# A change to a kernel

A Trainium2 kernel in raw Bass for eight cores. Each change is traced through the code before it is run; then its result is given, and at the end why.

## The inputs

From the reference program:

~~~python
D_MODEL = 1024
BATCH = 1
SEQ = 512
DEPTH = 1
CHUNK = 64
D_MIX = D_MODEL
D_SSM = D_MIX // 2
SSM_GROUP = 16
N_SSM_GROUPS = D_SSM // SSM_GROUP
SSM_STATE = 64
D_CONV = D_MIX - D_SSM
CONV_WIDTH = 31
D_IN_PROJ = D_SSM + 2 * D_CONV
PEER_HEADS = 8
PEER_KEYS = 128
PEER_EXPERTS = PEER_KEYS * PEER_KEYS
PEER_TOPK = 16
PEER_DKEY = 256
PEER_HALF = PEER_DKEY // 2
PEER_BLOCK = 128
EPS = 1e-6
DT_MIN = 0.001
DT_MAX = 0.1
kernel_name = "hybrid_s5_conformer_peer_block"
~~~

The reference program's inputs, by name, type and shape, before any split over the cores:

~~~text
x: float32 [1, 512, 1024]
norm1_g: float32 [1, 1024]
w_in: float32 [1, 1024, 1536]
lam_re: float32 [1, 32, 64]
lam_im: float32 [1, 32, 64]
log_dt: float32 [1, 32]
ssm_b_re: float32 [1, 32, 64, 16]
ssm_b_im: float32 [1, 32, 64, 16]
ssm_c_re: float32 [1, 32, 16, 64]
ssm_c_im: float32 [1, 32, 16, 64]
ssm_d: float32 [1, 512]
glu_w: float32 [1, 32, 16, 16]
glu_b: float32 [1, 512]
conv_w: float32 [1, 31, 512]
conv_b: float32 [1, 512]
conv_ln_g: float32 [1, 512]
conv_ln_b: float32 [1, 512]
w_out: float32 [1, 1024, 1024]
norm2_g: float32 [1, 1024]
peer_wq: float32 [1, 1024, 2048]
peer_k1: float32 [1, 128, 128]
peer_k2: float32 [1, 128, 128]
peer_u: float32 [1, 16384, 1024]
peer_v: float32 [1, 16384, 1024]
final_g: float32 [1024]
~~~

## The kernel

This version passes the check below. Parts that the changes do not touch are left out, as marked.

~~~python
from contextlib import ExitStack
import numpy as np
import concourse.bass as bass
from concourse import mybir
F32 = mybir.dt.float32
F32R = mybir.dt.float32r
U32 = mybir.dt.uint32
ALU = mybir.AluOpType
ACT = mybir.ActivationFunctionType
AX_X = mybir.AxisListType.X
CORES = 8
P = 128
D = 1024
T = 512
OWN = T // CORES
NC = D // P
BANK = 512
GROUPS, CH, STATE = 32, 16, 64
PAIRS = GROUPS // 2
D_SSM = GROUPS * CH
SUB = P // CH
NSUB = T // SUB
OWN_SUB = OWN // SUB
# ... lines 24 to 27 left out
HALF_SUB = SUB // 2
D_CONV = D - D_SSM
CT = D_CONV // P
WIDTH = 31
XC = 96
C0 = XC - OWN - (WIDTH - 1)
HEADS, KEYS, TOPK = 8, 128, 16
HP = HEADS // 2
EXPERTS = KEYS * KEYS
EPS = 1e-6
NEG = -3.0e38
U_SLOTS, V_SLOTS = 10, 11
BATCH = 4
V_LAG = BATCH + 1
ROUTE_AFTER = 1
# ... lines 43 to 49 stand in the diff
V_D = V_CW + CT * WIDTH
NV = V_D + CT
S_LR, S_LI, S_DT, S_BR, S_BI = (PAIRS * i for i in (0, 1, 2, 3, 3 + CH))
NS = S_BI + PAIRS * CH
PW = 2 * CH
QUADS = P // PW
TWO_PI = (6.28125, 0.0019350051879882812, 3.019916050e-07)
# ... lines 57 to 64 left out
REG_C = 21600
DVE_PARTS = 4
# ... lines 67 to 73 left out
    def step(self, ins):
        ins.then_inc(self.sem, 1)
        self.n += 1
        self.eng.wait_ge(self.sem, self.n)
# ... lines 78 to 83 left out
def build(nc, vecs, ssm, wdiag_d, cblk_d, bt_d, xw_d, xc_d, xr_d, winu_d, winc_d, wout_d, wq_d, bd_d, keys_d, g2_d, gf_d, u_tab, v_tab,
          out_d):
    with ExitStack() as ctx:
        def sb(name, shape, dt=F32):
            return ctx.enter_context(nc.sbuf_tensor(name, shape, dt))
        def sem(name):
            return ctx.enter_context(nc.semaphore(name))
        def sems(text):
            return map(sem, text.split())
# ... lines 93 to 99 stand in the diff
        keyT = sb("keyT", [P, 2, KEYS])
        bd = sb("bd", [P, CT, P])
        xr = sb("xr", [P, D])
        xn = sb("xn", [P, D])
        hc = sb("hc", [P, CT, XC])
        cv = sb("cv", [P, CT, OWN])
        cv_sq = sb("cv_sq", [P, CT, OWN])
        ln_std = sb("ln_std", [P, OWN])
        rstd = sb("rstd", [P, T // P])
        rstd_c = sb("rstd_c", [P, 1])
        ss2 = sb("ss2", [P, 4])
        x2T = sb("x2T", [P, NC, OWN])
        q_sb = sb("q_sb", [P, 4 * P])
        qT = sb("qT", [P, 2, P])
        dots = sb("dots", [P, HP, TOPK])
        gact = sb("gact", [P, HP, TOPK])
        gates = sb("gates", [P, HP, TOPK])
        eid = sb("eid", [P, HP, TOPK], U32)
        gstat = sb("gstat", [P, HP, 4])
# ... lines 119 to 142 stand in the diff
        own_s = [reg_b[:, i * 1024:(i + 1) * 1024].rearrange("p (a t) -> p a t", a=PAIRS) for i in range(4)]
        u_blk = own_s[3].rearrange("p (a q) t -> p a q t", q=QUADS)
        rot_a, rot_b = reg_b[:, 6656:7168], reg_b[:, 7168:7680]
        decay = reg_b[:, 6656:7680].rearrange("p (a t) -> p a t", a=PAIRS)
        wout = reg_b.rearrange("p (k n) -> p k n", k=NC)
        g2b, gfb, junk = (reg_b[:, i * 1024:(i + 1) * 1024] for i in range(3))
        v_lhs = reg_b[:, 3072:4096].rearrange("p (s k t) -> p s k t", s=LHS_SLOTS, k=BATCH)
# ... lines 150 to 158 left out
        topi = sb("topi", [P, 2, TOPK], U32)
        seli = sb("seli", [P, TOPK], U32)
        pos_u = sb("pos_u", [P, 2, TOPK], U32)
        TAB = PAIRS * (SUB + 1)
        with nc.sbuf_tensor("parts_c", [P, REG_C], F32R) as parts_c:
            pass
        reg_c = sb("reg_c", [P, REG_C])
# ... lines 166 to 177 left out
        rev_r, rev_i = (cut(PAIRS * SUB).rearrange("p (a k) -> p a k", a=PAIRS) for _ in range(2))
        small = cut(14 * PAIRS).rearrange("p (i a) -> p i a", i=14)
        m1_flat = cut(2 * PAIRS * P)
        m1 = m1_flat.rearrange("p (r a m) -> p r a m", r=2, a=PAIRS)
        ab_flat = cut(2 * PAIRS * P)
        ab_r, ab_i = (ab_flat[:, i * PAIRS * P:(i + 1) * PAIRS * P].rearrange("p (a j h) -> p a j h", a=PAIRS, j=SUB)
# ... lines 184 to 196 left out
        wdiag = reg_a[:, 8192:8192 + WIDTH * P].rearrange("p (k m) -> p k m", k=WIDTH)
        cprod = [reg_a[:, o:o + OWN * WIDTH].rearrange("p (t k) -> p t k", t=OWN) for o in (12288, 6144, 0)]
        wq = [reg[:, o:o + 4096].rearrange("p (k n) -> p k n", k=NC)
              for reg, o in ((reg_c, 0), (reg_a, 12288), (reg_a, 4096), (reg_a, 8192))]
        wq0_lo, wq0_hi = (parts_c[:, o:o + 4096].rearrange("p (k n) -> p k n", k=NC) for o in (0, 4096))
        x2_parts = parts_c[:, 8192:8192 + NC * P].rearrange("p (k e t) -> p k e t", k=NC, e=2)
        wc_hi, wc_lo = (parts_c[:, o:o + 4096].rearrange("p (a n) -> p a n", a=CT) for o in (9216, 13312))
        yc_hi, yc_lo = (parts_c[:, o:o + CT * P].rearrange("p (a e t) -> p a e t", a=CT, e=2) for o in (17408, 17920))
        uring = reg_c[:, 0:U_SLOTS * 1024].rearrange("p (s n) -> p s n", s=U_SLOTS)
        vring = reg_c[:, U_SLOTS * 1024:(U_SLOTS + V_SLOTS) * 1024].rearrange("p (s n) -> p s n", s=V_SLOTS)
        PS = ctx.enter_context(nc.psum_tensor("PS", [P, 8, BANK], F32))
        vec_in, prm_in, xc_in, misc_in, gb_in = sems("vec_in prm_in xc_in misc_in gb_in")
# ... lines 209 to 223 stand in the diff
        rev_done, abr_done, abi_done, turn_done, far_done, pw_done, ceff_done = sems(
            "rev_done abr_done abi_done turn_done far_done pw_done ceff_done")
        u_done, u_out, nat_out, uto_done, uto_out, own_in_done, bu_done, v_read = sems(
            "u_done u_out nat_out uto_done uto_out own_in_done bu_done v_read")
        scan_done, own_done, m1_part, m1_out, ut_done, us_out, z_done, z_read, hom_done = sems(
            "scan_done own_done m1_part m1_out ut_done us_out z_done z_read hom_done")
        y_done, y_out, gate_done, gsig_done, ys_done = sems("y_done y_out gate_done gsig_done ys_done")
        xcs_done, xcsq_done, msc_done, stdc_done, rstdc_done, v_done, g_done, gs_done, h_done, ht_done, hc_done = sems(
            "xcs_done xcsq_done msc_done stdc_done rstdc_done v_done g_done gs_done h_done ht_done hc_done")
        own_used, cv_done, mean_done, cen_done, cvsq_done, var_done, lnstd_done, hn_done, yc_done = sems(
            "own_used cv_done mean_done cen_done cvsq_done var_done lnstd_done hn_done yc_done")
        wo_done, x2_done, ss2_done, std2_done, rstd2_done, x2t_done, x2t_out, xn_done = sems(
            "wo_done x2_done ss2_done std2_done rstd2_done x2t_done x2t_out xn_done")
        q_done, q_out, qt_done, qt_out, s_done, s_used, top_done, eid_done, negmax_done, exp_done = sems(
            "q_done q_out qt_done qt_out s_done s_used top_done eid_done negmax_done exp_done")
        dots_done, gelu_done, lhs_done, v_used, u_used, peer_done, fin_done, fss_done, fstd_done, y_ready = sems(
            "dots_done gelu_done lhs_done v_used u_used peer_done fin_done fss_done fstd_done y_ready")
        out_stored = sem("out_stored")
        cprod_done, cprod_act, fss_sum, fgain_done, fgain_pool, frstd_done, y_scaled = sems(
# ... lines 243 to 247 left out
        def taps_of(a):
            own = hc[:, a, C0:C0 + OWN]
            w = vec[:, V_CW + a * WIDTH:V_CW + (a + 1) * WIDTH].rearrange("p (o k) -> p o k", o=1)
            return (bass.AP(tensor=own.tensor, offset=own.offset, ap=[*own.ap, [1, WIDTH]]),
                    w.broadcast_to([P, OWN, WIDTH]))
        def outer(k, c0):
            n = k.shape[-1]
            return (k.rearrange("p a (k o) -> p a k o", o=1).broadcast_to([P, PAIRS, n, CH]),
                    prm[:, c0:c0 + PAIRS * CH].rearrange("p (a o h) -> p a o h", a=PAIRS, o=1).broadcast_to(
                        [P, PAIRS, n, CH]))
        def turn_on(tt, step, r, i, n, more, ta, tb):
            lo, hi = slice(1, more + 1), slice(n + 1, n + more + 1)
            wr, wi = (x[:, :, n:n + 1].broadcast_to([P, PAIRS, more]) for x in (r, i))
            ta, tb = (x.rearrange("p (a k) -> p a k", a=PAIRS) for x in (ta, tb))
            tt(r[:, :, hi], r[:, :, lo], wr, ALU.mult)
            tt(ta, i[:, :, lo], wi, ALU.mult)
            tt(i[:, :, hi], r[:, :, lo], wi, ALU.mult)
            step(tt(tb, i[:, :, lo], wr, ALU.mult))
            tt(r[:, :, hi], r[:, :, hi], ta, ALU.subtract)
            step(tt(i[:, :, hi], i[:, :, hi], tb, ALU.add))
        def turn_back(tt, step, half):
# ... lines 269 to 273 left out
            step(tt(re, re, im, ALU.subtract))
            tt(s_r, s_r, s, ALU.mult)
            step(tt(s_i, s_i, c, ALU.mult))
            return tt(s_r, s_r, s_i, ALU.add)
        @block.sync
        def _(sp):
            for k in range(NC):
                sp.dma_start(xw[:, k, :], xw_d[:, k, :]).then_inc(chunk_in[k], 16)
                if k == 0:
                    sp.dma_start(vec[:], vecs).then_inc(vec_in, 16)
                sp.dma_start(winu[:, k, :], winu_d[:, k, :]).then_inc(chunk_in[k] if k else w0_in, 16)
# ... lines 285 to 288 left out
            sp.dma_start(xc, xc_d).then_inc(xc_in, 16)
# ... lines 290 to 293 left out
            sp.wait_ge(u_done, 4)
# ... lines 295 to 316 left out
        def _(pool):
            pool.iota(tab["kk"], [[0, PAIRS], [1, SUB + 1]], base=0, channel_multiplier=0,
                      allow_small_or_imprecise_dtypes=True).then_inc(pool_chain, 1)
            for at, n, base, each in ((0, OWN, 1, 1), (OWN, RUN, 0, SUB), (OWN + RUN, RUNS, 0, SUB * RUN)):
                pool.iota(steps[:, at:at + n], [[each, n]], base=base, channel_multiplier=0,
                          allow_small_or_imprecise_dtypes=True).then_inc(pool_chain, 1)
            pool.memset(ident[:], 0.0).then_inc(pool_chain, 1)
# ... lines 324 to 329 stand in the diff
            pool.wait_ge(pool_chain, 6)
            pool.affine_select(out=ident[:], in_=ident[:], compare_op=ALU.not_equal, fill=1.0, base=0,
                               pattern=[[-1, P]], channel_multiplier=1).then_inc(const_ok, 1)
            pool.affine_select(out=pair_eye[:], in_=pair_eye[:], compare_op=ALU.not_equal, fill=1.0, base=0,
                               pattern=[[-1, OWN]], channel_multiplier=1).then_inc(pool_chain, 1)
            pool.wait_ge(pool_chain, 7)
            pool.affine_select(out=pair_eye[:], in_=pair_eye[:], compare_op=ALU.not_equal, fill=1.0, base=-OWN,
# ... lines 337 to 355 stand in the diff
                pool.memset(far[:, :, 0:1], one)
                ins = pool.tensor_copy(far[:, :, 1:2], turn[:, :, OWN:OWN + 1])
            step(ins)
            for n, more in ((1, 1), (2, 2), (4, RUNS - 1 - 4)):
                turn_on(tt, step, far_r, far_i, n, more, spare[:, 0:PAIRS * more], spare[:, 384:384 + PAIRS * more])
            pool.wait_ge(mag_done, 1)
# ... lines 362 to 367 left out
            for half in range(2):
                pool.wait_ge(scan_done, half + 1)
                turn_back(tt, step, half).then_inc(own_done, 1)
            pool.wait_ge(hc_done, 1)
            for a in (3, 2):
                tt(cprod[a - 1], *taps_of(a), ALU.mult).then_inc(cprod_done, 1)
# ... lines 374 to 384 stand in the diff
            for kind, n in order:
                hp, k = divmod(n, TOPK)
                if kind == "u":
                    if k % 8 == 0:
                        pool.wait_ge(eid_done, n // 8 + 1)
                    s = n_u % U_SLOTS
# ... lines 391 to 402 left out
            pool.wait_ge(fin_done, 1)
            pool.wait_ge(gb_in, 32)
            tt(junk[0:OWN, 0:BANK], xr[0:OWN, 0:BANK], gfb[0:OWN, 0:BANK], ALU.mult).then_inc(fgain_pool, 1)
        @block.scalar
        def _(act):
            act.wait_ge(warm_zero, 1)
# ... lines 409 to 422 stand in the diff
            act.activation(small[:, 0, :], prm[:, S_DT:S_DT + PAIRS], ACT.Exp).then_inc(dt_done, 1)
            for k in range(1, 3):
                window_chunk(k)
            act.wait_ge(angle_done, 1)
            act.activation(tab["mag"], tab["exps"], ACT.Exp).then_inc(trig_done, 1)
            act.activation(tab["sin"], tab["red"], ACT.Sin).then_inc(trig_done, 1)
            act.activation(tab["sinh"], tab["half"], ACT.Sin).then_inc(trig_done, 1)
# ... lines 430 to 452 stand in the diff
            for j2 in range(2):
                act.activation(
                    uT.rearrange("p a (c j i) -> p j a c i", c=OWN_SUB, j=2)[:, j2],
                    PS[:, 4 + 2 * j2, :].rearrange("p (i a c) -> p a c i", i=HALF_SUB, a=CT)[:, :, 32 - OWN_SUB:32],
                    ACT.Copy).then_inc(uto_out, 1)
            def decay_table(n):
                act.wait_ge(m1_part, nth_table(n))
                act.activation(m1[:, n // 4, (n % 4) * 4:(n % 4) * 4 + 4, :].rearrange("p a m -> p (a m)"),
                               PS[:, 6 + n % 2, :], ACT.Copy).then_inc(m1_out, 1)
            def sub_inputs(n):
                act.wait_ge(ut_done, n + 1)
                for e in range(2):
                    for j2 in range(2):
                        src = PS[e * 64:(e + 1) * 64, 6 + n % 2, :].rearrange("p (a j c) -> p a j c", a=4, j=2)
                        dst = u_sub[j2 * 64:(j2 + 1) * 64].rearrange("p (a e) c -> p a e c", e=2)
                        act.activation(dst[:, 4 * n:4 * n + 4, e, 0:PAST], src[:, :, j2, 0:PAST], ACT.Copy
# ... lines 469 to 473 left out
            act.activation(g_sig, PS[0:XC, 5, :], ACT.Sigmoid, scale=rstd_c[0:XC]).then_inc(gs_done, 1)
            act.wait_ge(ht_done, 1)
            act.activation(hc[:].rearrange("p a t -> p (a t)"), PS[:, 7, 0:CT * XC], ACT.Copy).then_inc(hc_done, 1)
            act.wait_ge(hc_done, 1)
            for k in range(WIDTH):
                ins = act.activation(cprod[0][:, :, k], hc[:, 1, C0 + k:C0 + k + OWN], ACT.Copy,
                                     scale=vec[:, V_CW + WIDTH + k:V_CW + WIDTH + k + 1])
# ... lines 481 to 484 left out
            for a in range(CT):
                act.activation(y_sig[:, a, :], PS[:, 3, a * OWN:(a + 1) * OWN], ACT.Sigmoid,
                               bias=vec[:, V_GB + a:V_GB + a + 1]).then_inc(gsig_done, 1)
            act.activation(warm[:], epsc[:], ACT.Sqrt)
            def wq_parts(lo, hi):
                for k in range(lo, hi):
                    act.wait_ge(wq0_in[k // CT], 16)
                    act.activation(wq0_hi[:, k], wq[0][:, k], ACT.Copy).then_inc(hi_done, 1)
            act.wait_ge(wout_in[1], 16)
            for n in range(2 * CT):
                h, a = divmod(n, CT)
                half = slice(h * BANK, (h + 1) * BANK)
                act.activation(wc_hi[:, a, half], wout[:, CT + a, half], ACT.Copy).then_inc(hi_done, 1)
# ... lines 498 to 502 left out
            act.activation(ln_std[:], PS[:, 7, OWN:2 * OWN], ACT.Sqrt, bias=epsc[:]).then_inc(lnstd_done, 1)
            act.wait_ge(hn_done, 1)
            for a in range(CT):
                act.activation(yc[:, a], cv[:, a, :], ACT.Silu, bias=vec[:, V_LB + a:V_LB + a + 1],
                               scale=vec[:, V_LG + a:V_LG + a + 1]).then_inc(yc_done, 1)
            act.activation(warm[:], epsc[:], ACT.Sqrt)
# ... lines 509 to 513 left out
            act.activation(ss2[:, 1:2], ss2[:, 0:1], ACT.Sqrt, bias=epsc[:], scale=1.0 / D).then_inc(std2_done, 1)
            act.wait_ge(rstd2_done, 1)
            def query(hp):
                act.wait_ge(q_done, hp + 1)
                rows = slice(0, P if hp == 0 else OWN)
                act.activation(q_sb[rows], PS[rows, hp % 2, :], ACT.Copy, scale=ss2[rows, 2:3]).then_inc(q_out, 1)
                act.wait_ge(qt_done, hp + 1)
                act.activation(qT[:].rearrange("p i n -> p (i n)"), PS[:, 2, 0:2 * P], ACT.Copy).then_inc(qt_out, 1)
            def exps(hp):
                act.wait_ge(negmax_done, hp + 1)
                act.activation(gates[:, hp, :], selv[:, hp, :], ACT.Exp, bias=gstat[:, hp, 0:1]).then_inc(exp_done, 1)
# ... lines 525 to 528 left out
            for b in range(BATCHES):
                hp, i = divmod(b, PER_HP)
                act.wait_ge(dots_done, b + 1)
                part = slice(i * BATCH, (i + 1) * BATCH)
                act.activation(gact[:, hp, part], dots[:, hp, part], ACT.Gelu).then_inc(gelu_done, 1)
                if i == ROUTE_AFTER and hp + 1 < HP:
                    exps(hp + 1)
            act.activation(warm[:], epsc[:], ACT.Sqrt)
# ... lines 537 to 543 left out
            act.activation(ss2[0:OWN, 1:2], ss2[0:OWN, 2:3], ACT.Sqrt, bias=ss2[0:OWN, 3:4], scale=1.0 / D
                           ).then_inc(fstd_done, 1)
            act.wait_ge(frstd_done, 1)
            act.wait_ge(fgain_done, 1)
            act.activation(junk[0:OWN, BANK:D], junk[0:OWN, BANK:D], ACT.Copy, scale=ss2[0:OWN, 2:3]
                           ).then_inc(y_scaled, 1)
            act.wait_ge(y_scaled, 1)
# ... lines 551 to 580 stand in the diff
                for j in range(HALF_SUB):
                    for a in range(CT):
                        for j2 in range(2):
                            rows = slice(j2 * 64 + 32, j2 * 64 + 64)
                            mm = pe.transpose(PS[:, 4 + 2 * j2, (j * CT + a) * 32:(j * CT + a + 1) * 32],
                                              u_nat[rows, j, a * P:(a + 1) * P], ident[rows, rows])
                mm.then_inc(uto_done, 1)
            def own_states():
                pe.wait_ge(u_out, 4)
# ... lines 590 to 597 left out
            def transposes(i):
# ... lines 599 to 606 left out
                for a in range(4):
                    if a == 0 and kind == "table":
                        pe.wait_ge((abr_done, abi_done)[n // 4], 1)
                    if kind == "table":
                        src = (ab_r, ab_i)[n // 4][:, (n % 4) * 4 + a].rearrange("p j h -> p (j h)")
                    else:
                        src = u_sb[:, 2 * (4 * n + a):2 * (4 * n + a) + 2].rearrange("p g j h -> p (g j h)")
                    mm = pe.transpose(bank[:, a * P:(a + 1) * P], src, ident[:])
                mm.then_inc(m1_part if kind == "table" else ut_done, 1)
            def conv_product(half, k):
                if k == 0:
                    pe.wait_ge(winc_in[1 - half], 16)
                mm = pe.matmul(PS[0:XC, 4 + half, :], xc[:, k, :], winc[:, 1 - half, k, :],
# ... lines 620 to 622 left out
            def sub_states(half):
                pe.wait_ge(us_out, 8 * (half + 1))
                pe.wait_ge(v_read, 2)
                for ri in range(2):
                    for g in range(half * GROUPS // 2, (half + 1) * GROUPS // 2):
# ... lines 628 to 631 left out
            pe.wait_ge(xcs_done, 1)
# ... lines 633 to 637 left out
            pe.wait_ge(std_done, 1)
# ... lines 639 to 674 left out
            for a in range(CT):
                mm = pe.transpose(PS[:, 7, a * XC:(a + 1) * XC], h_sb[:, a * P:(a + 1) * P], ident[0:XC, 0:XC])
# ... lines 677 to 687 left out
            def taps(lo, hi):
                for k in range(lo, hi):
# ... lines 690 to 723 left out
            def turn_x2(h):
                pe.wait_ge(x2_done, h + 1)
                for k in range(CT):
                    c = h * BANK + k * P
                    mm = pe.transpose(PS[:, 6 + h, k * OWN:(k + 1) * OWN], xr[0:OWN, c:c + P], ident[0:OWN, 0:OWN])
                mm.then_inc(x2t_done, 1)
# ... lines 730 to 736 stand in the diff
                    if h == 1 and a == 1:
                        turn_x2(0)
                mm.then_inc(wo_done, 1)
            def first_queries():
                for k in range(NC):
                    if k == TURN_AT:
                        turn_x2(1)
                    if k % CT == 0:
                        pe.wait_ge(x2t_out, k // CT + 1)
# ... lines 746 to 752 stand in the diff
                mm.then_inc(q_done, 1)
            def queries(hp):
                if hp == 0:
                    first_queries()
                    return
                pe.wait_ge(wq_in[hp], 16)
# ... lines 759 to 800 left out
        def _(dve):
            ch = Chain(dve, dve_chain)
            step = ch.step
            tt, ts, stt = dve.tensor_tensor, dve.tensor_scalar, dve.scalar_tensor_tensor
            dt, lrdt, lidt, den, fr, fi, t1, t2, nr, t3, t4, zero, nfr, nfi = (small[:, i, :] for i in range(14))
            lr, li = prm[:, S_LR:S_LR + PAIRS], prm[:, S_LI:S_LI + PAIRS]
# ... lines 807 to 819 stand in the diff
            tt(lrdt, lr, dt, ALU.mult)
            step(tt(lidt, li, dt, ALU.mult))
            dve.sem_inc(exps_done, 1)
            tt(tab["exps"], per_k(lrdt), tab["kk"], ALU.mult)
            step(tt(tab["phi"], per_k(lidt), tab["kk"], ALU.mult))
            step(ts(tab["turns"], tab["phi"], 0.15915494309189535, MAGIC, ALU.mult, ALU.add))
            step(ts(tab["turns"], tab["turns"], -MAGIC, None, ALU.add))
            step(stt(tab["red"], tab["turns"], -TWO_PI[0], tab["phi"], ALU.mult, ALU.add))
            step(stt(tab["phi"], tab["turns"], -TWO_PI[1], tab["red"], ALU.mult, ALU.add))
# ... lines 829 to 836 stand in the diff
            tt(tab["pr"], tab["mag"], tab["cos"], ALU.mult)
            step(tt(tab["pi"], tab["mag"], tab["sin"], ALU.mult))
            a_i = tab["pi"][:, :, 1]
            ts(nr, tab["pr"][:, :, 1], -1.0, None, ALU.add)
            tt(t1, lr, lr, ALU.mult)
            step(tt(t2, li, li, ALU.mult))
            step(tt(den, t1, t2, ALU.add))
# ... lines 844 to 848 left out
            tt(fr, t1, t2, ALU.add)
            step(tt(fi, t3, t4, ALU.subtract))
            tt(fr, fr, den, ALU.mult)
            step(tt(fi, fi, den, ALU.mult))
            ts(nfr, fr, -1.0, None, ALU.mult)
            step(ts(nfi, fi, -1.0, None, ALU.mult))
            for j in range(SUB):
                dve.tensor_copy(rev_r[:, :, j], tab["pr"][:, :, SUB - 1 - j])
# ... lines 857 to 875 stand in the diff
            def per_m(x):
                return x.rearrange("p (a m) -> p a m", m=1).broadcast_to([P, PAIRS, PW])
            dve.wait_ge(cb_in, 32)
# ... lines 879 to 896 stand in the diff
            dve.wait_ge(uto_out, 2)
            for q in range(QUADS):
                rows = slice(q * PW, (q + 1) * PW)
                ins = dve.tensor_copy(u_blk[rows, :, q, :], uT[rows])
            ins.then_inc(own_in_done, 1)
            tt(u_skip, uT, vec[:, V_D:V_D + CT].rearrange("p (a o) -> p a o", o=1).broadcast_to([P, CT, OWN]), ALU.mult
               ).then_inc(own_in_done, 1)
            step(tt(t8, *outer(rev_i, S_BI), ALU.mult))
            tt(ab_r, ab_r, t8, ALU.subtract).then_inc(abr_done, 1)
            def by_bank(x):
                return x.rearrange("p (b q) t -> p b q t", q=QUADS)
            for half in range(2):
# ... lines 909 to 919 left out
                tt(d_r, d_r, r_r, ALU.add)
                step(tt(d_i, d_i, r_i, ALU.subtract))
                flat_d_r, flat_r_r, flat_d_i, flat_r_i, factors = (x[:, mine].rearrange("p a t -> p (a t)")
                                                                   for x in (*own_s, decay))
                dve.tensor_tensor_scan(flat_r_r, factors, flat_d_r, 0.0, ALU.mult, ALU.add)
                dve.tensor_tensor_scan(flat_r_i, factors, flat_d_i, 0.0, ALU.mult, ALU.add).then_inc(scan_done, 1)
            tt(c_eff[:, 1], c_in[:, 0], per_m(nfi), ALU.mult)
            step(tt(c_in[:, 1], c_in[:, 1], per_m(nfr), ALU.mult))
            step(tt(c_eff[:, 1], c_eff[:, 1], c_in[:, 1], ALU.add))
            dve.sem_inc(ceff_done, 1)
            def before_own(half):
# ... lines 931 to 935 left out
                n_r, n_i = (x[:, mine].rearrange("p a (o r) -> p a o r", o=1).broadcast_to([P, HALF, RUNS, RUN])
# ... lines 937 to 942 left out
                step(dve.tensor_reduce(s_run.rearrange("p i a q -> p (i a q)"),
                                       z_prod.rearrange("p i a (q r) -> p (i a q) r", r=RUN), AX_X, ALU.add))
                tt(s_run[:, 0], s_run[:, 0], s_run[:, 1], ALU.subtract)
                step(tt(s_run[:, 2], s_run[:, 2], s_run[:, 3], ALU.add))
# ... lines 947 to 949 left out
                step(dve.tensor_reduce(s_red, s_far, AX_X, ALU.add))
                tt(s_0[:, 0, mine], s_red[:, 0], s_red[:, 1], ALU.subtract)
                step(tt(s_0[:, 1, mine], s_red[:, 2], s_red[:, 3], ALU.add))
                st_r, st_i = (s_0[:, i, mine].rearrange("p (a m) -> p a m", m=1).broadcast_to([P, HALF, PW])
# ... lines 954 to 961 left out
                tt(c_in[:, 0, mine], c_in[:, 0, mine], t_r, ALU.add)
                tt(c_in[:, 1, mine], c_in[:, 1, mine], t_i, ALU.subtract).then_inc(hom_done, 1)
# ... lines 964 to 967 left out
            stt(h_sb, PS[0:XC, 4, :], rstd_c[0:XC], g_sig, ALU.mult, ALU.mult).then_inc(h_done, 1)
# ... lines 969 to 972 left out
            step(dve.tensor_reduce(cv[:, 1, :], cprod[0], AX_X, ALU.add))
            dve.wait_ge(cprod_done, 1)
            step(dve.tensor_reduce(cv[:, 3, :], cprod[2], AX_X, ALU.add))
# ... lines 976 to 981 left out
            step(dve.tensor_reduce(cv[:, 2, :], cprod[1], AX_X, ALU.add))
            dve.wait_ge(dconv_done, 1)
            def bias(lo, hi):
                return vec[:, V_CB + lo:V_CB + hi].rearrange("p (a o) -> p a o", o=1).broadcast_to([P, hi - lo, OWN])
            tt(cv[:, 0:1], PS[:, 7, 0:OWN].rearrange("p (a t) -> p a t", a=1), bias(0, 1), ALU.add)
            tt(cv[:, 1:CT], cv[:, 1:CT], bias(1, CT), ALU.add).then_inc(cv_done, 1)
            def per_a(x):
# ... lines 989 to 995 stand in the diff
            wq_rests(0, DVE_PARTS)
            dve.wait_ge(lnstd_done, 1)
            step(dve.reciprocal(ln_std[:], ln_std[:]))
            dve.wait_ge(cvsq_done, 1)
            dve.wait_ge(cen_done, 1)
            tt(cv[:], cv[:], per_a(ln_std[:]), ALU.mult).then_inc(hn_done, 1)
            for a in range(CT):
                dve.wait_ge(yc_done, a + 1)
                twice = yc[:, a].rearrange("p (o t) -> p o t", o=1).broadcast_to([P, 2, OWN])
                step(dve.tensor_copy(yc_hi[:, a], twice))
                tt(yc_lo[:, a], twice, yc_hi[:, a].bitcast(F32), ALU.subtract).then_inc(yc_cut, 1)
            def x2t_half(h):
                gains = vec[:, V_G2 + h * CT:V_G2 + (h + 1) * CT].rearrange("p (k o) -> p k o", o=1)
                return (PS[:, 6 + h, 0:CT * OWN].rearrange("p (k t) -> p k t", k=CT),
                        gains.broadcast_to([P, CT, OWN]))
            dve.wait_ge(misc_in, 48)
            for h in range(2):
                half = slice(h * BANK, (h + 1) * BANK)
                dve.wait_ge(wo_done, h + 1)
                tt(xr[:, half], PS[:, 4 + h, :], xr[:, half], ALU.add).then_inc(x2_done, 1)
# ... lines 1016 to 1019 left out
                for k in range(CT):
                    ins = stt(x2_parts[:, h * CT + k, 1], x2t_ps[:, k], vec[:, V_G2 + h * CT + k:V_G2 + h * CT + k + 1],
                              x2_parts[:, h * CT + k, 0].bitcast(F32), ALU.mult, ALU.subtract)
# ... lines 1023 to 1034 left out
            def top8(n, values, index, src, cut):
                part = slice(8 * n, 8 * n + 8)
                rows = range(len(src))
                for j in rows:
                    ins = dve.max(values[j][:, part], src[j])
                stage(ins)
                for j in rows:
                    ins = dve.max_index(index[j][:, part], values[j][:, part], src[j])
                    if n == 0:
                        ins = dve.match_replace(cut[j], values[j][:, part], src[j], NEG)
                stage(ins)
            def experts(hp, n):
                part = slice(8 * n, 8 * n + 8)
                ts(pos_u[:, 0, part], seli[:, part], 4, None, ALU.logical_shift_right)
                stage(ts(pos_u[:, 1, part], seli[:, part], TOPK - 1, None, ALU.bitwise_and))
                stage(dve.tensor_copy(pos_f[:, :, part], pos_u[:, :, part]))
                eq8 = eq[:, :, part]
                stage(tt(eq8, pos_f[:, :, part].rearrange("p i (k o) -> p i k o", o=1).broadcast_to([P, 2, 8, TOPK]),
                         iota16[:].rearrange("p (a b j) -> p a b j", a=1, b=1).broadcast_to([P, 2, 8, TOPK]),
                         ALU.is_equal))
                stage(tt(eq8, eq8, topf.rearrange("p i (o j) -> p i o j", o=1).broadcast_to([P, 2, 8, TOPK]),
                         ALU.mult))
                stage(dve.tensor_reduce(e12[:, :, part], eq8, AX_X, ALU.add))
                stt(eid[:, hp, part], e12[:, 0, part], float(KEYS), e12[:, 1, part], ALU.mult, ALU.add
                    ).then_inc(eid_done, 1)
            def route(hp):
# ... lines 1061 to 1068 left out
                stage(tt(cand.rearrange("p (i j) -> p i j", i=TOPK),
                         topv[:, 0].rearrange("p (i j) -> p i j", j=1).broadcast_to([P, TOPK, TOPK]),
                         topv[:, 1].rearrange("p (i j) -> p i j", i=1).broadcast_to([P, TOPK, TOPK]), ALU.add))
                top8(0, [selv[:, hp]], [seli[:]], [cand], [cand_cut])
                experts(hp, 0)
                ts(gstat[:, hp, 0:1], selv[:, hp, 0:1], -1.0, None, ALU.mult)
# ... lines 1075 to 1078 left out
            def dot(hp, k):
# ... lines 1080 to 1082 left out
                ins = stt(uring[:, s, :], uring[:, s, :], 1.0, xn[:], ALU.mult, ALU.mult, accum_out=dots[:, hp, k:k + 1])
                ins.then_inc(u_used, 1)
                n_u += 1
            def normalise(hp):
                dve.wait_ge(exp_done, hp + 1)
                step(dve.tensor_reduce(gstat[:, hp, 1:2], gates[:, hp, :], AX_X, ALU.add))
                step(dve.reciprocal(gstat[:, hp, 2:3], gstat[:, hp, 1:2]))
            def weights(b):
                hp, i = divmod(b, PER_HP)
                part = slice(i * BATCH, (i + 1) * BATCH)
                dve.wait_ge(gelu_done, b + 1)
                step(stt(gates[:, hp, part], gates[:, hp, part], gstat[:, hp, 2:3], gact[:, hp, part], ALU.mult,
# ... lines 1095 to 1097 left out
                tt(v_lhs[:, b % LHS_SLOTS], pair_eye[:].rearrange("p (o t) -> p o t", o=1).broadcast_to([P, BATCH, OWN]),
                   gates[:, hp, part].rearrange("p (k o) -> p k o", o=1).broadcast_to([P, BATCH, OWN]), ALU.mult
# ... lines 1100 to 1103 left out
            stt(xn[:], xr[:], ss2[:, 2:3], g2b, ALU.mult, ALU.mult).then_inc(xn_done, 1)
# ... lines 1105 to 1116 left out
            for h in range(2):
                half = slice(h * BANK, (h + 1) * BANK)
                dve.wait_ge(peer_done, h + 1)
                tt(xr[0:OWN, half], PS[0:OWN, 4 + h, :], xr[0:OWN, half], ALU.add).then_inc(fin_done, 1)
            second = slice(BANK, D)
# ... lines 1122 to 1124 left out
            ts(ss2[0:OWN, 3:4], ss2[0:OWN, 0:1], 1.0 / D, EPS, ALU.mult, ALU.add).then_inc(fss_sum, 1)
# ... lines 1126 to 1129 left out
            ts(junk[0:OWN, 0:BANK], junk[0:OWN, 0:BANK], ss2[0:OWN, 2:3], None, ALU.mult).then_inc(y_ready, 1)
def kernel(**inputs):
# ... lines 1132 to 1135 left out
    def channels(v):
        return v.reshape(-1, P).T
# ... lines 1138 to 1152 left out
    taps[range(P), :, range(P)] = layer["conv_w"].T[:P]
    cw = layer["conv_w"].T.reshape(CT, P, WIDTH).transpose(1, 0, 2).reshape(P, -1)
# ... lines 1155 to 1157 left out
    log_dt = np.broadcast_to(layer["log_dt"][:, None], (GROUPS, STATE))
# ... lines 1159 to 1165 left out
    keys = np.stack([layer["peer_k1"].T, layer["peer_k2"].T], axis=1)
    shared = {
# ... lines 1168 to 1170 left out
        "winu": chunks(layer["w_in"][:, :D_SSM]),
# ... lines 1172 to 1175 left out
        "g2": np.broadcast_to(layer["norm2_g"], (P, D)), "gf": np.broadcast_to(a["final_g"], (P, D)),
# ... lines 1177 to 1179 left out
    padded = np.concatenate([np.zeros((T - OWN, D), np.float32), x])
    sub_order = [*range(PAST - 1, -1, -1), *range(PAST, NSUB)]
    in_maps = []
    for c in range(CORES):
        window = padded[c * OWN:c * OWN + T]
        own = {
            "xw": window.reshape(NSUB, 2, HALF_SUB, NC, P)[sub_order].transpose(4, 3, 2, 1, 0).reshape(P, NC, T),
            "xc": window[T - XC:].reshape(XC, NC, P).transpose(2, 1, 0),
            "xr": np.concatenate([window[T - OWN:]] * 2),
# ... lines 1189 to 1193 left out
    out = nc.dram_tensor("out", (OWN, D), F32, kind="ExternalOutput").ap()
    build(nc, args["vecs"], args["ssm"], args["wdiag"], args["cblk"], args["bt"], args["xw"], args["xc"], args["xr"],
          args["winu"], args["winc"], args["wout"], args["wq"], args["bd"], args["keys"], args["g2"], args["gf"], args["u_tab"], args["v_tab"], out)
    result = run_bass_kernel_spmd(nc, in_maps, core_ids=list(range(CORES)))
    return np.concatenate([r["out"] for r in result.results])[None]
~~~

## The check

Each version is built for the chip and then run in the instruction-level simulator with its race detector on. The run must end, and the outputs must be finite and agree with the reference within bounds. A version can fail by a data race, a semaphore race, a deadlock, NaN or inf, wrong values, a read of memory that it has not written, or a refusal by the build. The simulator fills memory that was never written with NaN and refuses most reads of bytes that still belong to an earlier tile.

## Change 1, to the kernel above

~~~diff
--- before.py
+++ after.py
@@ -43,7 +43,6 @@
 BATCHES = HP * TOPK // BATCH
 PER_HP = TOPK // BATCH
 LHS_SLOTS = 4
-RING = 4
 HALF = PAIRS // 2
 V_G1, V_G2, V_LG, V_LB, V_CB, V_GB = 0, 8, 16, 20, 24, 28
 V_CW = 32
@@ -93,7 +92,8 @@
         vec = sb("vec", [P, NV])
         ident = sb("ident", [P, P])
         mean_w = sb("mean_w", [P, P])
-        ones = sb("ones", [P, 1])
+        ones = sb("ones", [P, 32])
+        nth = sb("nth", [P, 1])
         epsc = sb("epsc", [P, 1])
         iota16 = sb("iota16", [P, TOPK])
         pair_eye = sb("pair_eye", [P, OWN])
@@ -119,24 +119,21 @@
         warm = sb("warm", [P, 1])
         steps = sb("steps", [P, N_MAGS])
         yc = sb("yc", [P, CT, OWN])
-        with nc.sbuf_tensor("parts", [P, 4 * 4096], F32R) as parts:
-            pass
         reg_a = sb("reg_a", [P, 4 * 4096])
         xw = reg_a[:, 0:4096].rearrange("p (k t) -> p k t", k=NC)
         winu = reg_a[:, 4096:8192].rearrange("p (k n) -> p k n", k=NC)
         winc = reg_a[:, 8192:16384].rearrange("p (h k n) -> p h k n", h=2, k=NC)
-        ring = parts[:, 12288:16384].rearrange("p (s i n) -> p s i n", s=RING, i=2)
-        x_lo, w_lo = (parts[:, o:o + 4096].rearrange("p (k n) -> p k n", k=NC) for o in (0, 4096))
+        xg = reg_a[:, 12288:16384].rearrange("p (k t) -> p k t", k=NC)
         u_sb = reg_a[:, 0:2048].rearrange("p (g j h) -> p g j h", g=GROUPS, j=4)
         u_sub = reg_a[:, 2048:4096].rearrange("p (g c) -> p g c", g=GROUPS)
         u_nat = reg_a[:, 4096:6144].rearrange("p (j n) -> p j n", j=4)
+        sq_part = reg_a[:, 4096:4096 + T]
         z_prod = reg_a[:, 4096:4096 + 4 * HALF * PAST].rearrange("p (i a c) -> p i a c", i=4, a=HALF)
         yT = reg_a[:, 2048:2304].rearrange("p (a t) -> p a t", a=CT)
         y_sig = reg_a[:, 2304:2560].rearrange("p (a t) -> p a t", a=CT)
         ys2 = reg_a[:, 2560:3072].rearrange("p (a e t) -> p a e t", a=CT, e=2)
         reg_b = sb("reg_b", [P, 8192])
         sq = reg_b[:, 0:4096].rearrange("p (k t) -> p k t", k=NC)
-        sq_sum = sq[:, 0, :]
         xc = reg_b[:, 4096:4864].rearrange("p (k t) -> p k t", k=NC)
         xc_sq = reg_b[:, 4864:5632].rearrange("p (k t) -> p k t", k=NC)
         g_sig, h_sb = reg_b[0:XC, 5632:6144], reg_b[0:XC, 6144:6656]
@@ -209,15 +206,15 @@
         chunk_in = [sem(f"chunk_in{k}") for k in range(NC)]
         w0_in = sem("w0_in")
         yc_cut, wq_lo_done, x2t_whole = sems("yc_cut wq_lo_done x2t_whole")
-        hi_done, x_lo_done, w_lo_done, chunk_used = sems("hi_done x_lo_done w_lo_done chunk_used")
+        xg_done, hi_done, w_lo_done = sems("xg_done hi_done w_lo_done")
         winc_in = [sem(f"winc_in{k}") for k in range(2)]
         wout_in = [sem(f"wout_in{k}") for k in range(2)]
         wq0_in = [sem(f"wq0_in{k}") for k in range(2)]
         wq_in = [sem(f"wq_in{k}") for k in range(HP)]
         const_ok, dve_chain, pool_chain, pool_tables = sems(
             "const_ok dve_chain pool_chain pool_tables")
-        sq_done, sq_added, ms_done, std_done, rstd_done = sems(
-            "sq_done sq_added ms_done std_done rstd_done")
+        sq_done, sq_added, sq_out, ms_done, std_done, rstd_done = sems(
+            "sq_done sq_added sq_out ms_done std_done rstd_done")
         cb_in, warm_zero, wdiag_in, dconv_done = sems("cb_in warm_zero wdiag_in dconv_done")
         dt_done, exps_done, angle_done, trig_done, mag_done = sems(
             "dt_done exps_done angle_done trig_done mag_done")
@@ -324,6 +321,7 @@
             pool.memset(pair_eye[:], 0.0).then_inc(pool_chain, 1)
             pool.memset(ones[:], 1.0).then_inc(const_ok, 1)
             pool.memset(epsc[:], EPS).then_inc(const_ok, 1)
+            pool.memset(nth[:], 1.0 / 32).then_inc(const_ok, 1)
             pool.memset(mean_w[:], 1.0 / D_CONV).then_inc(const_ok, 1)
             pool.iota(iota16[:], [[1, TOPK]], base=0, channel_multiplier=0,
                       allow_small_or_imprecise_dtypes=True).then_inc(const_ok, 1)
@@ -337,19 +335,6 @@
                                pattern=[[-1, OWN]], channel_multiplier=1).then_inc(const_ok, 1)
             chain = Chain(pool, pool_tables)
             step, tt = chain.step, pool.tensor_tensor
-            for k in range(NC):
-                pool.wait_ge(hi_done, 2 * k + 2)
-                pool.tensor_tensor(w_lo[:, k], winu[:, k, :], ring[:, k % RING, 1].bitcast(F32), ALU.subtract
-                                   ).then_inc(w_lo_done, 1)
-            pool.wait_ge(sq_done, NC)
-            for n in (4, 2):
-                step(tt(sq[:, 0:n, :], sq[:, 0:n, :], sq[:, n:2 * n, :], ALU.add))
-            tt(sq_sum, sq_sum, sq[:, 1, :], ALU.add).then_inc(sq_added, 1)
-            t8 = m1_flat[:, PAIRS * P:].rearrange("p (a k h) -> p a k h", a=PAIRS, k=SUB)
-            pool.wait_ge(rev_done, 1)
-            tt(ab_i, *outer(rev_r, S_BI), ALU.mult)
-            step(tt(t8, *outer(rev_i, S_BR), ALU.mult))
-            tt(ab_i, ab_i, t8, ALU.add).then_inc(abi_done, 1)
             pool.wait_ge(turn_done, 1)
             for near, far, turn, one in ((near_r, far_r, turn_r, 1.0), (near_i, far_i, turn_i, 0.0)):
                 pool.tensor_copy(near, turn[:, :, 0:OWN:SUB])
@@ -374,11 +359,11 @@
             for n in range(2 * CT):
                 h, a = divmod(n, CT)
                 half = slice(h * BANK, (h + 1) * BANK)
-                pool.wait_ge(hi_done, 2 * NC + n + 1)
+                pool.wait_ge(hi_done, n + 1)
                 tt(wc_lo[:, a, half], wout[:, CT + a, half], wc_hi[:, a, half].bitcast(F32), ALU.subtract
                    ).then_inc(w_lo_done, 1)
             for k in range(DVE_PARTS, NC):
-                pool.wait_ge(hi_done, 2 * NC + 2 * CT + k + 1)
+                pool.wait_ge(hi_done, 2 * CT + k + 1)
                 tt(wq0_lo[:, k], wq[0][:, k], wq0_hi[:, k].bitcast(F32), ALU.subtract).then_inc(w_lo_done, 1)
             n_u = n_v = 0
             pool.wait_ge(y_done, 1)
@@ -409,14 +394,9 @@
             act.activation(warm[:], warm[:], ACT.Exp)
             act.wait_ge(vec_in, 16)
             def window_chunk(k):
-                if k >= RING:
-                    act.wait_ge(chunk_used, k - RING + 1)
                 act.wait_ge(chunk_in[k], 32 if k else 16)
-                act.activation(ring[:, k % RING, 0], xw[:, k, :], ACT.Copy, scale=vec[:, V_G1 + k:V_G1 + k + 1]
-                               ).then_inc(hi_done, 1)
-                if k == 0:
-                    act.wait_ge(w0_in, 16)
-                act.activation(ring[:, k % RING, 1], winu[:, k, :], ACT.Copy).then_inc(hi_done, 1)
+                act.activation(xg[:, k, :], xw[:, k, :], ACT.Copy, scale=vec[:, V_G1 + k:V_G1 + k + 1]
+                               ).then_inc(xg_done, 1)
                 act.activation(sq[:, k, :], xw[:, k, :], ACT.Square).then_inc(sq_done, 1)
             window_chunk(0)
             act.wait_ge(prm_in, 16)
@@ -430,23 +410,26 @@
             for k in range(3, NC):
                 window_chunk(k)
             act.wait_ge(exps_done, 1)
+            act.wait_ge(pool_chain, 4)
             for a in range(PAIRS):
                 ins = act.activation(mags[:, a, :], steps[:], ACT.Exp, scale=small[:, 1, a:a + 1])
             ins.then_inc(mag_done, 1)
             act.wait_ge(xc_in, 16)
             act.activation(xc_sq, xc, ACT.Square).then_inc(xcsq_done, 1)
-            act.wait_ge(const_ok, 6)
+            act.wait_ge(const_ok, 7)
             act.activation(warm[:], epsc[:], ACT.Sqrt)
+            act.wait_ge(sq_added, 2)
+            act.activation(sq_part, PS[:, 7, :], ACT.Copy).then_inc(sq_out, 1)
             act.wait_ge(ms_done, 1)
-            act.activation(rstd[:], PS[:, 7, 0:T // P], ACT.Sqrt, bias=epsc[:], scale=1.0 / D).then_inc(std_done, 1)
+            act.activation(rstd[:], PS[:, 4, 0:T // P], ACT.Sqrt, bias=epsc[:], scale=1.0 / D).then_inc(std_done, 1)
             act.wait_ge(msc_done, 1)
             act.activation(rstd_c[0:XC], PS[0:XC, 6, 0:1], ACT.Sqrt, bias=epsc[0:XC], scale=1.0 / D
                            ).then_inc(stdc_done, 1)
             act.wait_ge(rstd_done, 1)
             act.wait_ge(u_done, 4)
-            for j in range(2):
+            for j in range(T // P):
                 act.activation(u_nat[:, j, :], PS[:, j, :], ACT.Copy, scale=rstd[:, j:j + 1]).then_inc(nat_out, 1)
-            for j in range(2):
+            for j in range(T // P):
                 act.activation(u_sb[:, :, j, :], PS[:, j, :].rearrange("p (g h) -> p g h", g=GROUPS), ACT.Copy,
                                scale=rstd[:, j:j + 1]).then_inc(u_out, 1)
             act.wait_ge(uto_done, 1)
@@ -551,30 +534,36 @@
             act.dma_start(out_d[:, BANK:D], junk[0:OWN, BANK:D]).then_inc(out_stored, 16)
         @block.tensor
         def _(pe):
+            def square_sums(half):
+                pe.wait_ge(const_ok, 7)
+                for q in range(4):
+                    k = half * 4 + q
+                    pe.wait_ge(sq_done, k + 1)
+                    mm = pe.matmul(PS[q * 32:(q + 1) * 32, 7, :], ones[:], sq[:, k, :], start=(half == 0),
+                                   stop=(half == 1))
+                mm.then_inc(sq_added, 1)
             for k in range(NC):
-                hi = ring[:, k % RING]
-                pe.wait_ge(hi_done, 2 * k + 2)
-                for part in range(3):
-                    if part == 1:
-                        pe.wait_ge(x_lo_done, k + 1)
-                    if part == 2:
-                        pe.wait_ge(w_lo_done, k + 1)
-                    for j in range(4):
-                        mm = pe.matmul(PS[:, j, :], (x_lo[:, k] if part == 1 else hi[:, 0])[:, j * P:(j + 1) * P],
-                                       w_lo[:, k] if part == 2 else hi[:, 1], start=(k == 0 and part == 0),
-                                       stop=(k == NC - 1 and part == 2))
-                        if k == NC - 1 and part == 2:
-                            mm.then_inc(u_done, 1)
-                if k < NC - RING:
-                    mm.then_inc(chunk_used, 1)
-            pe.wait_ge(const_ok, 6)
-            pe.wait_ge(sq_added, 1)
+                pe.wait_ge(xg_done, k + 1)
+                if k == 0:
+                    pe.wait_ge(w0_in, 16)
+                else:
+                    pe.wait_ge(chunk_in[k], 32)
+                if k == 5:
+                    square_sums(0)
+                if k == NC - 1:
+                    square_sums(1)
+                for j in range(4):
+                    mm = pe.matmul(PS[:, j, :], xg[:, k, j * P:(j + 1) * P], winu[:, k, :], start=(k == 0),
+                                   stop=(k == NC - 1))
+                    if k == NC - 1:
+                        mm.then_inc(u_done, 1)
+            pe.wait_ge(sq_out, 1)
             for j in range(T // P):
-                mm = pe.matmul(PS[:, 7, j:j + 1], sq_sum[:, j * P:(j + 1) * P], ones[:], start=True, stop=True)
+                mm = pe.matmul(PS[:, 4, j:j + 1], sq_part[:, j * P:(j + 1) * P], nth[:], start=True, stop=True)
             mm.then_inc(ms_done, 1)
             pe.wait_ge(xcsq_done, 1)
             for k in range(NC):
-                mm = pe.matmul(PS[0:XC, 6, 0:1], xc_sq[:, k, :], ones[:], start=(k == 0), stop=(k == NC - 1))
+                mm = pe.matmul(PS[0:XC, 6, 0:1], xc_sq[:, k, :], ones[:, 0:1], start=(k == 0), stop=(k == NC - 1))
             mm.then_inc(msc_done, 1)
             def own_inputs():
                 pe.wait_ge(nat_out, 4)
@@ -730,7 +719,7 @@
             for h in range(2):
                 for a in range(CT):
                     pe.wait_ge(yc_cut, a + 1)
-                    pe.wait_ge(w_lo_done, NC + h * CT + a + 1)
+                    pe.wait_ge(w_lo_done, h * CT + a + 1)
                     project(h, wc_hi[:, a], yc_hi[:, a])
                     project(h, wc_hi[:, a], yc_lo[:, a])
                     mm = project(h, wc_lo[:, a], yc_hi[:, a], stop=(a == CT - 1))
@@ -746,7 +735,7 @@
                     if k < DVE_PARTS:
                         pe.wait_ge(wq_lo_done, k + 1)
                     else:
-                        pe.wait_ge(w_lo_done, NC + 2 * CT + k - DVE_PARTS + 1)
+                        pe.wait_ge(w_lo_done, 2 * CT + k - DVE_PARTS + 1)
                     for n, w in enumerate((wq0_hi, wq0_lo)):
                         mm = pe.matmul(PS[:, 0, :], x2_parts[:, k].rearrange("p e t -> p (e t)"), w[:, k],
                                        start=(k == 0 and n == 0), stop=(k == NC - 1 and n == 1))
@@ -807,13 +796,6 @@
             def per_k(x):
                 return x.rearrange("p (a k) -> p a k", k=1).broadcast_to([P, PAIRS, SUB + 1])
             dve.memset(warm[:], 0.0).then_inc(warm_zero, 1)
-            def window_rest(k):
-                dve.wait_ge(vec_in, 16)
-                dve.wait_ge(hi_done, 2 * k + 1)
-                dve.wait_ge(sq_done, k + 1)
-                stt(x_lo[:, k], xw[:, k, :], vec[:, V_G1 + k:V_G1 + k + 1], ring[:, k % RING, 0].bitcast(F32),
-                    ALU.mult, ALU.subtract).then_inc(x_lo_done, 1)
-            window_rest(0)
             dve.wait_ge(prm_in, 16)
             dve.wait_ge(dt_done, 1)
             dve.wait_ge(pool_chain, 1)
@@ -829,8 +811,6 @@
             step(stt(tab["red"], tab["turns"], -TWO_PI[2], tab["phi"], ALU.mult, ALU.add))
             step(ts(tab["red"], tab["red"], PI_IN, -PI_IN, ALU.min, ALU.max))
             ts(tab["half"], tab["red"], 0.5, None, ALU.mult).then_inc(angle_done, 1)
-            for k in (1, 2):
-                window_rest(k)
             dve.wait_ge(trig_done, 3)
             step(tt(tab["cos"], tab["sinh"], tab["sinh"], ALU.mult))
             step(ts(tab["cos"], tab["cos"], -2.0, 1.0, ALU.mult, ALU.add))
@@ -857,19 +837,15 @@
                 ins = dve.tensor_copy(rev_i[:, :, j], tab["pi"][:, :, SUB - 1 - j])
             step(ins)
             dve.sem_inc(rev_done, 1)
-            for k in (3, 4):
-                window_rest(k)
+            dve.wait_ge(xcsq_done, 1)
+            dve.wait_ge(vec_in, 16)
+            tt(xc, xc, vec[:, V_G1:V_G1 + NC].rearrange("p (k o) -> p k o", o=1).broadcast_to([P, NC, XC]), ALU.mult
+               ).then_inc(xcs_done, 1)
             dve.tensor_copy(turn_r[:, :, 0:SUB + 1], tab["cos"])
             step(dve.tensor_copy(turn_i[:, :, 0:SUB + 1], tab["sin"]))
             for n in (8, 16, 32):
-                if n > 8:
-                    window_rest(5 if n == 16 else 6)
                 turn_on(tt, step, turn_r, turn_i, n, n, rot_a[:, 0:PAIRS * n], rot_b[:, 0:PAIRS * n])
             dve.sem_inc(turn_done, 1)
-            window_rest(7)
-            dve.wait_ge(xcsq_done, 1)
-            tt(xc, xc, vec[:, V_G1:V_G1 + NC].rearrange("p (k o) -> p k o", o=1).broadcast_to([P, NC, XC]), ALU.mult
-               ).then_inc(xcs_done, 1)
             step(dve.memset(zero, 0.0))
             step(dve.tensor_copy(decay, tab["mag"][:, :, 1:2].broadcast_to([P, PAIRS, OWN])))
             step(dve.tensor_copy(decay[:, :, 0], zero))
@@ -879,18 +855,15 @@
             tt(c_eff[:, 0], c_in[:, 0], per_m(fr), ALU.mult)
             step(tt(c_eff[:, 1], c_in[:, 1], per_m(fi), ALU.mult))
             step(tt(c_eff[:, 0], c_eff[:, 0], c_eff[:, 1], ALU.subtract))
+            t8 = m1_flat[:, PAIRS * P:].rearrange("p (a k h) -> p a k h", a=PAIRS, k=SUB)
+            tt(ab_i, *outer(rev_r, S_BI), ALU.mult)
+            step(tt(t8, *outer(rev_i, S_BR), ALU.mult))
+            tt(ab_i, ab_i, t8, ALU.add).then_inc(abi_done, 1)
             dve.wait_ge(std_done, 1)
             dve.reciprocal(rstd[:], rstd[:]).then_inc(rstd_done, 1)
-            dve.wait_ge(rstd_done, 1)
-            dve.wait_ge(u_done, 4)
-            for j in range(2, 4):
-                ts(u_nat[:, j, :], PS[:, j, :], rstd[:, j:j + 1], None, ALU.mult).then_inc(nat_out, 1)
-            for j in range(2, 4):
-                ts(u_sb[:, :, j, :], PS[:, j, :].rearrange("p (g h) -> p g h", g=GROUPS), rstd[:, j:j + 1], None, ALU.mult
-                   ).then_inc(u_out, 1)
             dve.wait_ge(stdc_done, 1)
             dve.reciprocal(rstd_c[0:XC], rstd_c[0:XC]).then_inc(rstdc_done, 1)
-            dve.wait_ge(sq_added, 1)
+            dve.wait_ge(sq_added, 2)
             step(dve.memset(u_blk, 0.0))
             t8 = m1_flat[:, 0:PAIRS * P].rearrange("p (a k h) -> p a k h", a=PAIRS, k=SUB)
             tt(ab_r, *outer(rev_r, S_BR), ALU.mult)
@@ -989,7 +962,7 @@
                 return x.rearrange("p (o t) -> p o t", o=1).broadcast_to([P, CT, OWN])
             def wq_rests(lo, hi):
                 for k in range(lo, hi):
-                    dve.wait_ge(hi_done, 2 * NC + 2 * CT + k + 1)
+                    dve.wait_ge(hi_done, 2 * CT + k + 1)
                     tt(wq0_lo[:, k], wq[0][:, k], wq0_hi[:, k].bitcast(F32), ALU.subtract).then_inc(wq_lo_done, 1)
             dve.wait_ge(mean_done, 1)
             tt(cv[:], cv[:], per_a(PS[:, 7, 0:OWN]), ALU.subtract).then_inc(cen_done, 1)
~~~

### Trace

1. Hunks in order.
 - `RING` is dropped.
 - `ones` grows to [P, 32]; `nth` [P, 1] is new.
 - `parts`, `ring`, `x_lo`, `w_lo` and `sq_sum` go; `xg` (reg_a 12288:16384) and `sq_part` (reg_a 4096:4608) come.
 - Semaphores: `x_lo_done` and `chunk_used` go; `xg_done` and `sq_out` come.
 - Pool: one memset with `const_ok` added; splits, square tree and `ab_i` removed; `hi_done` thresholds lowered by 2*NC.
 - Scalar: `window_chunk` rewritten; `pool_chain` wait added; `const_ok` 7; copy of bank 7 to `sq_part`; root from bank 4; four `u_nat` and four `u_sb` copies.
 - Tensor: `square_sums` into bank 7, one fp32 product per chunk and block, mean into bank 4, `w_lo_done` thresholds lowered by NC.
 - Vector: `window_rest` removed, `xcs_done` earlier, `ab_i` added, the u copies removed, `sq_added` 2, `hi_done` lowered.

2. Space. `ones` adds 124 bytes per partition and `nth` one small slot. The old `parts` was released before `reg_a` was allocated, so dropping it returns nothing. The value of `N_MAGS`, the width of `steps`, is in left-out lines, so the total cannot be formed; growth is small.

3. Constants. `const_ok` now counts `ones`, `epsc`, `nth`, `mean_w`, `iota16`, `ident` and `pair_eye`: seven. Scalar and Tensor wait for 7. All increments come from Pool, whose only waits before them are `pool_chain` 6 and 7, its own counts. `nth` is read after `square_sums` has waited for 7.

4. `xg`. Trip k=0: Scalar waits `chunk_in[0]` 16 (xw only), writes `xg[:, 0]`, `xg_done`=1; Tensor waits `xg_done` 1 and `w0_in` 16. Trip k=4: `chunk_in[4]` 32 covers xw and winu on both engines, `xg_done` 5. Trip k=7: `xg_done` 8, then four products each raise `u_done`, to 4. Eight slots of 512 fill 12288:16384 and none is reused, so the slots of `xg` do not need `chunk_used`. Does the load of `winc[:, 1]` over the same bytes come too early? Its line is left out, but the old ring held these bytes until the last products too, and Sync has `sp.wait_ge(u_done, 4)`. The occupied range and its end are unchanged.

5. Squares. `square_sums(0)` at k=5 waits `sq_done` 1 to 4, and `square_sums(1)` at k=7 waits 5 to 8. Could Tensor wait for a square whose producer waits on Tensor? `window_chunk` waits only on `chunk_in`, and Scalar between chunks only on `prm_in` and `angle_done`, which need no Tensor work. No cycle.
 Operands: stationary [128, 32], moving [128, 512], output 32 partitions at 0, 32, 64, 96 of bank 7. Output is 512 fp32, one bank exactly. Each quadrant has its own group, opened in half 0 and added to in half 1; the Trainium skill's PSUM page says the first-matmul flag clears bits only over the quadrants written, so the four groups are independent. Different column tiles may also share a bank.

6. Value. Quadrant q holds the sum of chunks q and q+4, replicated on 32 rows. The product with `nth` = 1/32 over 128 rows gives 32 * (1/32) * all four quadrants, the whole sum. `scale=1.0 / D` then matches the old mean. The projection is now an unsplit fp32 product of `xg` and `winu`, the same mathematics as the three-part form.

7. `sq_part` lies on `winu[:, 0]`. Does Tensor still read it when Scalar writes? Scalar waits `sq_added` 2, raised by the last matmul of `square_sums(1)`, issued at k=7 after the k=0 products. The TensorE page states that matmuls start and complete in program order, so those reads are over. The k=7 products still pending read chunk 7, at 7680:8192. Next, `u_nat[:, 0]` overwrites `sq_part`: Scalar has waited `ms_done`, raised by the last reader. `u_nat[:, 1..3]` lie on winu chunks 1 to 3, released by `u_done` 4. `u_sb` covers xw chunks 0 to 3, whose readers are Scalar's own copies and squares, known complete through `xg_done`, `sq_done`, Tensor and back by `u_done`/`ms_done`.

8. Banks. Bank 7 is read by Scalar between `sq_added` 2 and `sq_out`; Tensor waits `sq_out` before going on, so later transposes into bank 7 come after. The mean now sits in bank 4 until `std_done`. Does something write bank 4 first? The u transposes use banks 4 and 6, but `own_inputs` waits `nat_out` 4, and Scalar raises `nat_out` after both root activations and `rstd_done`. `conv_product(0, k)` also writes bank 4; its call lines are left out. It accumulates there for the late `h_sb` read, so it must follow the u transposes in that bank, hence `nat_out`. `conv_product(1, k)` uses bank 5. Closed as far as the printed lines go.

9. u copies. Scalar now makes `nat_out` 4 and `u_out` 4 alone, meeting both Tensor waits. It has waited `rstd_done` and `u_done` 4. Vector lost its `u_done` wait; its next writes are `u_blk` on sq chunks 6 and 7, and `sq_added` 2 says Tensor has read every sq chunk.

10. Removed waits. Scalar's `mags` reads `steps`, which Pool writes with counts 2 to 4 of `pool_chain`; formerly `chunk_used` brought that order indirectly. The new `act.wait_ge(pool_chain, 4)` replaces it; Pool's first four increments are exactly the iotas. `mags` can now also run before Vector finishes `rev`; whether its bytes alias a table is in left-out lines and is not guessed at. Vector's `vec_in` wait went with `window_rest`, and a new `dve.wait_ge(vec_in, 16)` precedes the gain product.

11. Early `xcs`. Vector waits `xcsq_done` after `rev_done`. Scalar reaches it needing `angle_done`, `exps_done`, `pool_chain` and `xc_in`, all earlier than that point on Vector. Scalar's later wait `ms_done` comes after. No cycle. `xc` at reg_b 4096:4864 avoids `rot_a` at 6656.

12. `ab_i` on Vector. `rev_r` and `rev_i` are stepped, `prm_in` waited, and `step` orders `t8` before the addition. Its scratch is the upper half of `m1_flat`; Scalar writes that half only for tables n>=4, after Tensor has waited `abi_done`. Then `t8` moves to the lower half, as before, for `ab_r`. The work depends on no Tensor result, so `abi_done` always arrives. Pool loses this and waits `turn_done`. Whether Pool's `spare` touches these bytes is in left-out lines; under the old code it would already have met unsynchronised table readers.

13. Thresholds. `hi_done` now starts with the `wc_hi` copies: n+1 up to 8, then 8+k+1 for `wq0_hi`. Pool k=4 waits 13, Vector k=0 waits 9: both correct. `w_lo_done`: `wc_lo` gives 1 to 8, Tensor waits h*4+a+1; Pool's k=4 gives 9, and Tensor waits 8+0+1 = 9.

14. Weighing. No printed line yields a fault. The riskiest new access is `sq_part` over winu chunk 0, closed by `act.wait_ge(sq_added, 2)` and in-order matmuls; next is the mean in bank 4, closed by `nat_out` 4. Residual risk is hidden aliasing of `mags` or `spare` and the unseen space total. The forecast is a pass.

Verdict before the run: it passes the check (chance of passing: 75 in 100).

### Result

The version passed the check. It also gave the right result on a Trainium2 chip.

## Why change 1 passed

A near version failed with a data race:

~~~text
RaceCondition: Single-core race (core 0)
READ(steps) without proper synchronization with prior op WRITE(steps) which is Pool instruction #7, but this READ is only synchronized with Pool instructions through #6.
Prior Instruction I-102 :  PL Iota out=[dt.float32@steps_set:[[79, 128], [1, 64]]] pattern=[[1, 64]] base=1 channel_multiplier=0  update:S[pool_chain]++1
Current Instruction I-749 : ACT Activation wait:S[exps_done]>=1 out=[dt.float32@reg_c_set+16448:[[21600, 128], [1, 79]]] in=[dt.float32@steps_set:[[79, 128], [1, 79]], 0, dt.float32@reg_c_set+4464:[[21600, 128], [1, 1]], 0] func=ActivationFunctionType.Exp 
~~~

From that version to this one:

~~~diff
--- before.py
+++ after.py
@@ -411,4 +411,5 @@
                 window_chunk(k)
             act.wait_ge(exps_done, 1)
+            act.wait_ge(pool_chain, 4)
             for a in range(PAIRS):
                 ins = act.activation(mags[:, a, :], steps[:], ACT.Exp, scale=small[:, 1, a:a + 1])
@@ -421,5 +422,5 @@
             act.activation(sq_part, PS[:, 7, :], ACT.Copy).then_inc(sq_out, 1)
             act.wait_ge(ms_done, 1)
-            act.activation(rstd[:], PS[:, 6, 8:8 + T // P], ACT.Sqrt, bias=epsc[:], scale=1.0 / D).then_inc(std_done, 1)
+            act.activation(rstd[:], PS[:, 4, 0:T // P], ACT.Sqrt, bias=epsc[:], scale=1.0 / D).then_inc(std_done, 1)
             act.wait_ge(msc_done, 1)
             act.activation(rstd_c[0:XC], PS[0:XC, 6, 0:1], ACT.Sqrt, bias=epsc[0:XC], scale=1.0 / D
@@ -559,5 +560,5 @@
             pe.wait_ge(sq_out, 1)
             for j in range(T // P):
-                mm = pe.matmul(PS[:, 6, 8 + j:9 + j], sq_part[:, j * P:(j + 1) * P], nth[:], start=True, stop=True)
+                mm = pe.matmul(PS[:, 4, j:j + 1], sq_part[:, j * P:(j + 1) * P], nth[:], start=True, stop=True)
             mm.then_inc(ms_done, 1)
             pe.wait_ge(xcsq_done, 1)
~~~

The place most easily broken is Scalar's read of `steps` in the `mags` loop. Pool writes `steps` with three iotas, raising `pool_chain` to 2, 3 and 4; `act.wait_ge(pool_chain, 4)` makes the read follow all three.

In the kernel before the change no such line was needed. From `k >= RING` on, Scalar waited `chunk_used`; Tensor raised it after waiting `w_lo_done`, which Pool raised only after its own `pool.wait_ge(pool_chain, 6)`. The change deletes that path.

The near version had only `act.wait_ge(exps_done, 1)`. Vector raises `exps_done` after `dve.wait_ge(pool_chain, 1)`, which covers only the `tab["kk"]` iota. The message agrees: I-749 waits `S[exps_done]>=1`, is ordered through Pool #6 (likely that iota), and races I-102, Pool #7, the iota with `base=1` over 64 elements. I-749 reads 79 elements, so the other two iotas were likely uncovered as well. The added wait is the line that differs for this read; the other two hunks move the mean from bank 6 to bank 4 and touch neither `steps` nor its order.

The deciding rule comes from the message and the code: a read of what another engine wrote needs a wait that covers that write, directly or through other engines. The architecture page agrees that engines synchronise only through semaphores.

The reuse of `winu[:, 0]` as `sq_part` holds through `act.wait_ge(sq_added, 2)` and matmuls completing in program order.

The trace in hindsight. The forecast was right. Step 10 decided it: it traced the lost order through `chunk_used`, and counted the four iotas against the new wait.

Step 6, "the same mathematics as the three-part form", is false: the old parts were hi·hi, lo·hi and hi·lo, so the product of `x_lo` and `w_lo` was dropped, while the new product keeps it.

Step 9, "its next writes are `u_blk`", is false: `rstd_c` is written first.

Step 11, "all earlier than that point on Vector", is false of two of its four counts: Pool raises `pool_chain`, and the load that Sync issues raises `xc_in`.

Steps 4, 8, 10 and 12 leaned on left-out lines. The remark in step 12 about Pool's `spare` having "already" met readers is a guess: the old Pool finished `ab_i` itself before the far tables. The pass settles, for the simulator, the doubts about space and about aliasing of `mags` and `spare`.

To carry over. When a change removes semaphore traffic between engines, list every earlier write that the removed chain ordered indirectly, such as constants built once by Pool. Check that the count the reader still waits for covers the last of those writes.
